# A change to a kernel

A Trainium2 kernel in raw Bass. Each change is traced through the code before it is run; then its result is given, and at the end why.

## The inputs

From the reference program:

~~~python
D_MODEL = 1024
BATCH = 1
SEQ = 256
DEPTH = 2
GRID_W = 64
CTX_LEN = 256
HEAD_DIM = 64
A_HEADS = 8
A_KV_HEADS = 2
B_HEADS = 8
NB_KH_MAX = 8
NB_KW = 16
C_HEADS = 16
C_KV_HEADS = 2
C_WINDOW = 128
Q_BLOCK = 128
D_FF = 2816
CONV_W = 3
ROPE_THETA = 10000.0
LN_EPS = 1e-5
RMS_EPS = 1e-6
NEG = -1e30
DN_ALPHA = (2 * DEPTH) ** 0.25
DN_BETA = (8 * DEPTH) ** -0.25
N_EVEN = (DEPTH + 1) // 2
N_ODD = DEPTH // 2
A_Q = A_HEADS * HEAD_DIM
A_KV = A_KV_HEADS * HEAD_DIM
B_W = B_HEADS * HEAD_DIM
EVEN_IN = A_Q + 2 * A_KV + 3 * B_W
EVEN_MIX = A_Q + B_W
C_Q = C_HEADS * HEAD_DIM
C_KV = C_KV_HEADS * HEAD_DIM
ODD_IN = C_Q + 2 * C_KV
ODD_MIX = C_Q
CHUNK = 64
EPS = 1e-6
MLA_HEADS = 6
MLA_Q_RANK = 256
MLA_KV_RANK = 128
MLA_NOPE = 64
MLA_ROPE = 32
MLA_V = 64
DIFF_HEADS = 6
DIFF_QK = 32
DIFF_V = 2 * DIFF_QK
CH_HEADS = 4
CH_HD = 64
CH_LEFT = 8
CH_BAND = (CH_LEFT + 1) * CHUNK
REL_MAX = 256
N_REL = REL_MAX + CHUNK
MLA_WIDTH = MLA_HEADS * MLA_V
DIFF_WIDTH = DIFF_HEADS * DIFF_V
def setup_inputs(seed=0):
    out = dict(first_inputs(seed))
    for name, value in second_inputs(seed + 1).items():
        if name != "x":
            out[name + "_2"] = value
    return out
def setup_inputs(seed=0):
    import zlib
    import numpy as np
    out = dict(_drawn_inputs(seed))
    spreads = {}
    factors = {'ev_q_gain': 8.0,
     'ev_k_gain': 8.0,
     'ev_rpb': 8.0,
     'od_sink': 8.0,
     'ffn_conv_b': 6.391,
     'attn_norm_2': 4.201,
     'mla_q_norm_2': 8.0,
     'mla_kv_norm_2': 6.359,
     'diff_norm_2': 32.078,
     'mla_out_norm_2': 23.999,
     'chunk_out_norm_2': 26.579,
     'ffn_norm_2': 7.429,
     'ffn_conv_b_2': 6.984,
     'final_norm_2': 26.992}
    for name, (base, spread) in spreads.items():
        noise = np.random.default_rng([zlib.crc32(name.encode()), seed]).standard_normal(out[name].shape)
        drawn = base * np.exp(spread * noise) if base else spread * noise
        out[name] = __import__('jax').numpy.asarray(drawn.astype(out[name].dtype))
    for name, factor in factors.items():
        out[name] = (out[name] * factor).astype(out[name].dtype)
    return out
~~~

## The kernel

This version passes the check below. Parts that the changes do not touch are left out, as marked.

~~~python
from contextlib import ExitStack
import numpy as np
import concourse.bass as bass
from concourse import mybir
F = mybir.dt.float32
R = mybir.dt.float32r
I32 = mybir.dt.int32
ALU = mybir.AluOpType
ACT = mybir.ActivationFunctionType
AX = mybir.AxisListType.X
ALPHA = float((2 * 2) ** 0.25)
NEG = -1e30
# ... lines 13 to 25 left out
    def up(self, *keys, by=1):
        self.n += by
        for key in keys:
            self.value[key] = self.n
        return self.sem, by
    def at(self, key):
        return self.sem, self.value.get(key, 1)
# ... lines 33 to 36 left out
        self.engine, self.seen = engine, {}
    def wait_ge(self, sem, value):
        if self.seen.get(sem, 0) < value:
            self.seen[sem] = value
            self.engine.wait_ge(sem, value)
# ... lines 42 to 109 left out
def _build(nc, T, ctx):
    def sb(name, shape, dt=F):
# ... lines 112 to 114 left out
    xh, xl = xx[:, 0, :, :], xx[:, 1, :, :]
# ... lines 116 to 121 left out
    tmp = sb("tmp", [128, 2, 512])
# ... lines 123 to 138 left out
    psum = ctx.enter_context(nc.psum_tensor("ps", [128, 4096], F))
    ps = [psum[:, 512 * i:512 * i + 512] for i in range(8)]
    S = Signals(nc, ctx)
# ... lines 142 to 150 left out
    tmp4 = tmp[:, :, :].rearrange("p a (b n) -> p (a b) n", b=2)
    def vec(name, i=0, w=None):
# ... lines 153 to 167 left out
    KV = J["ev_w_in", 2]
    SPLITS = [j for j, o in enumerate(ORDER) if o[3] == "split" and j != KV]
# ... lines 170 to 175 left out
    HOME = {KV: (10240, 12288), J["down0", 10]: (0, 2048), J["od_w_in", 4]: (4608, 6656), J["ev_w_out", 3]: (7168, 9216), J["od_w_out", 3]: (7168, 9216)}
# ... lines 177 to 201 left out
    def place_used(j):
        name = ORDER[j][0]
        if j not in HOME:
            return [(S.proj, ("use", TURNS[NTH[j] - NSPL]))] if NTH[j] >= NSPL else []
# ... lines 206 to 229 left out
        return (S.lop if j in ON_POOL and (j, half) != (J["win0", 1], 1) else S.lo).at((j, half))
# ... lines 231 to 266 left out
        return up in ("fin0", "fin1") and 1 <= f < 20
# ... lines 268 to 293 left out
    def units_of(stage):
        units = []
        for h in range(0, 16, 2):
            b_, g = stage == "ev" and h >= 8, h % 8
            for t in (0, 1, 2) if stage == "ev" else t2:
# ... lines 299 to 306 left out
                for part in range(2):
                    tq = 128 * (t + part if ctx else t)
                    k0 = 256 if ctx else 256 * part
                    for r in range(2):
                        rows_ = slice(64 * r, 64 * r + 64)
                        s.append((r, slice(256 * part, 256 * part + 256), Q[rows_, tq:tq + 128], K[rows_, k0:k0 + 256]))
                for j in range(4):
                    tq = 128 * (t + j // 2 if ctx else t)
                    kt = 2 + j % 2 if ctx else j
                    v.append((slice(tq, tq + 128), [a[:, kt, c:c + 64] for a, c in V],
                              j == 0 or ctx and j == 2, j == 3 or ctx and j == 1))
                u = dict(s=s, v=v, bank=6 + h // 2 % 2, first=t == 0, t=t, h=h, kind="",
                         maps=[(r, slice(256 * p, 256 * p + 256)) for r in range(2) for p in range(2)] if ctx else
                         [(r, slice(0, 512)) for r in range(2)],
# ... lines 321 to 336 left out
    class Att2:
        n, lag = 11, 2
        tiles = (slice(0, 128), slice(128, 384))
# ... lines 340 to 350 left out
        def rows(self, i, m):
            r = 64 * (i % 2) + 32 * m if i < 6 else 64 * m
            return slice(r, r + (32 if i < 6 else 64))
# ... lines 354 to 362 left out
    ATT = {
        "ev": Att("ev", "ev", [P4a[:, 0, :, :], P4a[:, 1, :, :], tmp[:, :, :], AR(18432, 2, 512)], [AR(2048, 2, 512), AR(6656, 2, 512)]),
# ... lines 365 to 370 left out
    def tensor_program(e, q):
# ... lines 372 to 389 left out
        def mm3(out, A, B, first, last):
            e.matmul(out, A[0], B[0], start=first, stop=False)
# ... lines 392 to 414 left out
                q.wait_ge(*S.gps.at(("adasum", 4 * j + g)))
                m = e.matmul(ps[7][32 * g:32 * g + 32, 0:256], onep[:, 3 - j:35 - j], ADA_SUM[:, j % 2, g, :],
                             start=j == 0, stop=j == 3)
            m.then_inc(*S.ada.up(("sums", j)))
            if j == 3:
                free[7] = [(S.vec, "sumrows")]
        def sums_finish():
            q.wait_ge(*S.vec.at("sumrows"))
            for f in range(2):
                m = e.transpose(ps[7][:, 128 * f:128 * f + 128], adat[:, 1, 128 * f:128 * f + 128], ident)
            m.then_inc(*S.adat.up("sums"))
            free[7] = [(S.mods, "sums")]
        def ada_finish(n):
            b, w = ada_bank(n), 2 * len(GROUPS[n])
            q.wait_ge(*S.sel.at("select"))
            wait_bank(b)
            for f in range(2):
                m = e.matmul(ps[b][:, w * f:w * f + w], adat[:, n % 2, 128 * f:128 * f + 128], select[:, 0:w],
                             start=True, stop=True)
            m.then_inc(*S.adat.up(n))
            free[b] = [(S.mods, n)]
        def features(key, tiles, ks, banks, wait):
            q.wait_ge(*S.cs.at("cs"))
            for k in ks:
                b = banks[k % len(banks)]
                for signal, at in wait(k):
                    q.wait_ge(*signal.at(at))
                wait_bank(b)
                for n_, t in enumerate(tiles):
                    m = e.transpose(ps[b][:, 128 * n_:128 * n_ + 128], XH[:, t, 128 * k:128 * k + 128], ident)
                m.then_inc(*S.tr.up((key, k)))
                BANK[key, k] = b
                if feature_kind(key) == "each":
                    free[b] = [(S.xl, (key, k))]
                else:
                    free[b] = [(S.act if by_act(key, k) else S.vec, ("feat", key, k))]
# ... lines 451 to 456 stand in the diff
            bs = {t: bank() for t in tiles}
            wait_chunk(j)
            def product(t, k):
                tk = slice(128 * t, 128 * t + 128)
                m = mm3(ps[bs[t]][:, 0:256], (xh[:, k, tk], xl[:, k, tk]), (hv[:, k, :], lv[:, k, :]), k == 0, k == 7)
                if k == 7:
                    m.then_inc(*S.proj.up((key, t), ("use", j)))
            if xkey:
                for t in tiles:
                    wait_bank(bs[t])
                for k in range(8):
                    wait_feature(xkey, k)
                    for t in tiles:
                        product(t, k)
            else:
                for t in tiles:
                    wait_bank(bs[t])
                    for k in range(8):
                        product(t, k)
                        beside(t, k)
            for t in tiles:
                BANK[key, t] = bs[t]
                if turns:
                    take_turn((key, t))
                    wait_copied(bs[t], (key, t))
            return bs
        def columns(name, i, n, key):
            j = J[name, i]
            hv, lv = (v.rearrange("p (k n) -> p k n", k=8) for v in (hi_of(j), lo_of(j)))
            wait_chunk(j)
            for f in range(2):
                b = bank()
                wait_bank(b)
                fs = slice(128 * f, 128 * f + 128)
                for k in range(8):
                    m = mm3(ps[b][:, 0:n], (hv[:, k, fs], lv[:, k, fs]), (xh[:, k, 0:n], xl[:, k, 0:n]), k == 0, k == 7)
                m.then_inc(*S.proj.up((key, f), ("use", j)))
# ... lines 494 to 496 left out
        def head_features(key, js, src, toks, wait, side=None):
# ... lines 498 to 510 left out
        def attention1(A, ready, fill=lambda i: None):
# ... lines 512 to 531 left out
            def values(i):
# ... lines 533 to 535 left out
                if u["first"]:
                    wait_bank(b)
                for j, (tk, v, first, last) in enumerate(u["v"]):
                    for m in range(2):
                        r = e.matmul(ps[b][64 * m:64 * m + 64, tk], v[m], A.PT[i % 2][:, m, 128 * j:128 * j + 128],
                                     start=first, stop=last)
# ... lines 542 to 552 left out
        def out_rows(name, nk2, ntile, xkeys, between=lambda: None):
            held = (7, 9, 10, 8) if name in HELD else (nk2 - 2, nk2 - 1)
            def mms(t, c, half):
# ... lines 556 to 558 left out
                tk = slice(128 * t, 128 * t + 128)
                ns = slice(512 * half, 512 * half + 512)
# ... lines 561 to 569 left out
            for c in range(nk2 - len(held)):
# ... lines 571 to 576 left out
                m.then_inc(*S.proj.up(("use", J[name, c])))
            for t in range(ntile):
                for half in range(2):
                    if t == ntile - 1 and half:
                        between()
                    for c in held:
# ... lines 583 to 585 left out
                        if t == ntile - 1 and half:
                            keys.append(("use", J[name, c]))
# ... lines 588 to 590 left out
        def hidden(up, f, part, g, n, ks=range(8)):
            j, b = J[up, f], 2 * (f % 3) + part
            hv, lv = (v.rearrange("p (k n) -> p k n", k=8) for v in (hi_of(j), lo_of(j)))
            fs, tk = slice(128 * part, 128 * part + 128), slice(256 * g, 256 * g + n)
# ... lines 595 to 597 left out
        def hidden_beside(up, f, part):
            j, b = J[up, f], 2 * (f % 3) + part
            hv, lv = (v.rearrange("p (k n) -> p k n", k=8) for v in (hi_of(j), lo_of(j)))
            fs = slice(128 * part, 128 * part + 128)
# ... lines 602 to 610 left out
        def by_features(up, key, g, turn=lambda k: None):
# ... lines 612 to 618 left out
                    m = hidden(up, 0, part, g, 256, [k])
                turn(k)
            return m
        def ffn(up, down, first, ngrp, ada_every=False):
            for f in range(first, NT):
                wait_chunk(J[up, f])
                if ngrp == 2 and f == NT - 1:
                    for part in range(2):
                        wait_bank(2 * (f % 3) + part)
                    for k in range(8):
                        for part in range(2):
                            m = hidden(up, f, part, 0, 256 * ngrp, [k])
                            if k == 7:
                                m.then_inc(*S.proj.up((up, f, part), ("use", J[up, f])))
                        if k == 1:
                            m.then_inc(*S.proj.up(("read", up, k)))
                for part in range(2) if ngrp == 1 or f < NT - 1 else ():
                    if part and ada_every:
                        for n_, i in ADA_AT.get(f, ()):
                            ada(n_, i)
                        if f in SUM_AT:
                            ada_sums(SUM_AT[f])
                    wait_bank(2 * (f % 3) + part)
                    m = hidden_beside(up, f, part) if in_halves(up, f) else hidden(up, f, part, 0, 256 * ngrp)
                    m.then_inc(*S.proj.up((up, f, part), ("use", J[up, f])))
                hidden_free(up, f)
                if ada_every and f in FINISH_AT:
                    ada_finish(FINISH_AT[f])
                if ada_every and f == SUM_FINISH:
                    sums_finish()
        def first_hidden(up, key, turn=lambda k: None):
            by_features(up, key, 0, turn).then_inc(*S.proj.up((up, 0, 0), (up, 0, 1), ("use", J[up, 0])))
            hidden_free(up, 0)
        bs = [bank() for _ in t4]
        def first(k, tiles=t4):
            j, half = J["ev_w_in", k // 4], k % 4 // 2
# ... lines 655 to 662 stand in the diff
                    m.then_inc(*S.proj.up(("q0", t), ("q1", t), ("use", j)))
                elif k == 3 and t == 3:
                    m.then_inc(*S.proj.up(("use", j)))
        def early_kv(k, tiles=t4):
# ... lines 667 to 679 stand in the diff
        q.wait_ge(*S.xt[0].at("xT"))
        for n in range(13):
            g = n % 4
# ... lines 683 to 693 stand in the diff
        first(2, (2,))
        ada_finish(2)
        first(2, (3,))
        for k in (3, 4, 5):
            first(k)
        early_kv(0)
# ... lines 700 to 708 stand in the diff
            first(k)
        for k in (6, 7):
            early_kv(k)
        for t in t4:
            BANK["q0", t] = BANK["q1", t] = bs[t]
            BANK["kv", t] = KV_BANK[t // 2]
            free[bs[t]] = [(S.ea, ("qk", 2 * t)), (S.ea, ("qk", 2 * t + 1))]
        for t in t2:
            free[KV_BANK[t]] = [(S.ea, ("va", 2 * t)), (S.ea, ("va", 2 * t + 1))]
        nb[0] = 0
        more = iter([(n, i) for n in (4, 5) for i in range(8)])
        count = iter(LATER)
        def ada_few():
            for _ in range(next(count)):
                ada(*next(more))
        ada_few()
        columns("ev_w_in", 3, 512, "qb0")
        ada_few()
        columns("ev_w_in", 4, 512, "qb1")
        ada_few()
        columns("ev_w_in", 5, 512, "kb0")
        ada_few()
        columns("ev_w_in", 6, 512, "kb1")
        ada_few()
        tokens("ev_w_in", 7, "vb0", t4)
        ada_finish(4)
        ada_few()
        done = [(S.vec, ("qk", 11))]
        head_features("qt", range(4), lambda t, j: QS0[:, t, 128 * j:128 * j + 128], t4, done)
        ada_few()
        head_features("kt", range(2), lambda t, j: KS[:, t, j, :, :].rearrange("p two d -> p (two d)"), t4, done)
        ada_finish(5)
        for key in [("vb0", 3), ("vb0", 2), ("kt", 1), ("kt", 0), ("qt", 3), ("qt", 2)]:
            q.wait_ge(*copied(key))
        def last_values(i):
# ... lines 744 to 759 left out
                (S.act if k >= 4 else S.vec, ("xh", l, which, t, k // 2)) for t in tiles])
# ... lines 761 to 768 left out
        by_features("up0", ("f", 0, 1), 1).then_inc(*S.proj.up(("up0", 0, 0), ("up0", 0, 1), ("use", J["up0", 0])))
        hidden_free("up0", 0)
        for part in range(2):
            hidden("up0", 1, part, 1, 256).then_inc(*S.proj.up(("up0", 1, part), ("use", J["up0", 1])))
# ... lines 773 to 825 left out
        for l in range(2):
# ... lines 827 to 833 left out
            def first_rows(t, xs, bs):
                tk = slice(128 * t, 128 * t + 128)
                for x in xs:
# ... lines 837 to 845 left out
                    if x == 7:
                        m.then_inc(*S.proj.up(((win, 0), t), *([("use", j)] if t else [])))
                    elif x == 3 and t:
                        m.then_inc(*S.proj.up(("use", j)))
                BANK[(win, 0), t] = bs[t]
                free[bs[t]] = [(side[t], ((win, 0), t))]
            def part_tokens(i, part, w, bs, key, ks=range(4)):
# ... lines 853 to 857 left out
                for k in ks:
                    x = 4 * part + k
                    for t in t2:
                        tk = slice(128 * t, 128 * t + 128)
                        m = mm3(ps[bs[t]][:, 0:w], (xh[:, x, tk], xl[:, x, tk]), (hv[:, k, :], lv[:, k, :]), x == 0, x == 7)
                        if k == 3:
                            m.then_inc(*S.proj.up((key, t), ("use", j)))
# ... lines 865 to 867 left out
            def column(i, f):
                j, b = J[win, i], bank()
                hv, lv = (v.rearrange("p (k n) -> p k n", k=8) for v in (hi_of(j), lo_of(j)))
                fs = slice(128 * f, 128 * f + 128)
# ... lines 872 to 876 left out
                m.then_inc(*S.proj.up(((win, i), f), ("use", j)))
                BANK[(win, i), f] = b
                free[b] = [(side[f], ((win, i), f))]
            def chunk_values(t):
                j, b = J[win, 9], bank()
                hv, lv = (v.rearrange("p (k n) -> p k n", k=8) for v in (hi_of(j), lo_of(j)))
                tk = slice(128 * t, 128 * t + 128)
# ... lines 884 to 887 left out
                m.then_inc(*S.proj.up(((win, 9), t), ("use", j)))
# ... lines 889 to 908 left out
            def up_queries():
# ... lines 910 to 912 left out
                for n_ in range(6):
                    b, g = bank(), 3 * (n_ % 2) + n_ // 2
                    wait_bank(b)
                    for k in range(2):
                        wait_feature(("m", l), k)
                        fs = slice(128 * g, 128 * g + 128)
                        m = mm3(ps[b][:, 0:256], (hv[:, k, fs], lv[:, k, fs]), (xh[:, k, 256:512], xl[:, k, 256:512]),
                                k == 0, k == 1)
                    m.then_inc(*S.proj.up(("uq", l, g), ("use", j)))
                    BANK["uq", l, g] = b
                    free[b] = [(side[n_ % 2], ("uq", l, g))]
            def up_keys():
# ... lines 925 to 928 left out
                for g, b in enumerate((6, 7, 4)):
                    wait_bank(b)
                    fs = slice(128 * g, 128 * g + 128)
# ... lines 932 to 935 left out
            def up_values():
                j = J[f"ukv{l}", 0]
                hv, lv = hi_of(j), lo_of(j)
                for t, b in enumerate((4, 6)):
                    wait_bank(b)
                    tk = slice(256 + 128 * t, 384 + 128 * t)
                    m = mm3(ps[b][:, 0:384], (xh[:, 2, tk], xl[:, 2, tk]), (hv[:, 384:768], lv[:, 384:768]), True, True)
                    m.then_inc(*S.proj.up(("vm", l, t), ("use", j)))
# ... lines 944 to 1023 left out
            def out(name, t, ks, first, last, c=None):
                if first:
                    for b in at[name][t]:
                        wait_bank(b)
                tk = slice(256 + 128 * t, 384 + 128 * t)
                for half in range(2):
                    ns = slice(512 * half, 512 * half + 512)
                    for k in ks:
# ... lines 1032 to 1035 left out
                        m = mm3(ps[at[name][t][half]][:, :], (xh[:, k, tk], xl[:, k, tk]), (hv[:, ns], lv[:, ns]),
                                first and k == ks[0], last and k == ks[-1])
                    used = [("use", J[f"wout{l}", c])] if half and c is not None else []
# ... lines 1039 to 1135 left out
    def copies_vb(copy, i, tiles=range(4)):
# ... lines 1137 to 1139 left out
    def copies_heads(copy, key, js, dst, ntok, scale=None, wait=()):
# ... lines 1141 to 1143 left out
    QK = []
    for i_ in range(2):
        QK += [(("qk", 2 * t + i_), f"q{i_}", t, 4, qg, [QS0[:, t, 256 * i_:256 * i_ + 256].rearrange(
            "p (h d) -> p h d", h=4)], True) for t in t4]
    QK.sort(key=lambda tile: tile[0])
    QK += [(("qk", 8 + t), "kv", t, 2, kg, [KS[:, t, :, 0, :], KS[:, t, :, 1, :]], True) for t in t4]
# ... lines 1150 to 1163 left out
    def feature_cols(key):
        if key[0] == "a":
            return slice(128 * key[2], 128 * key[2] + 128)
        g = key[2] if key[0] == "f" else key[1] if key[0] == "f1" else 0
        return slice(256 * g, 256 * g + 256)
# ... lines 1169 to 1183 left out
    def scalar_program(e, q):
        def copy(key, dst, src, ready, scale=None, wait=()):
            if SIDE.get(key, "act") != "act":
                return
            q.wait_ge(*ready[0].at(ready[1]))
            for signal, at in wait:
                q.wait_ge(*signal.at(at))
            (e.mul(dst, src, scale) if scale else e.copy(dst, src)).then_inc(*S.ea.up(key))
# ... lines 1192 to 1209 left out
        def features(key, ks=range(8), wait=()):
            for k in ks:
# ... lines 1212 to 1219 left out
                if by_act(key, k):
# ... lines 1221 to 1223 left out
                    e.activation(feature_slot(k), src, ACT.Identity, bias=s2, scale=s).then_inc(*S.act.up(("feat", key, k)))
                q.wait_ge(*(S.act if by_act(key, k) else S.vec).at(("feat", key, k)))
                e.copy(dst, feature_slot(k)).then_inc(*S.xh.up((key, k)))
        def qk(tile):
            key, bank, t, nh, _, _, norm = tile
            x, y = qk_views(key, nh)
            q.wait_ge(*S.proj.at((bank, t)))
            if key[1] >= 2:
                q.wait_ge(*S.vec.at((key[0], key[1] - 2)))
            o = ps[BANK.get((bank, t), 0)][:, 256 if bank == "q1" or bank == "kv" and t % 2 else 0:]
            e.copy(x, o[:, 0:64 * nh].rearrange("p (h d) -> p h d", h=nh)).then_inc(*S.ea.up(key))
            if norm:
                q.wait_ge(*S.ea.last())
                e.activation(y, x, ACT.Square).then_inc(*S.act.up(("sq", key)))
            if nh == 2:
                e.copy((VA if norm else VA1)[:, t, :], o[:, 128:256]).then_inc(*S.ea.up(("va" if norm else "ova", t)))
        def attention1(A, used, fill=lambda i: None, ahead=lambda i: None):
# ... lines 1241 to 1262 left out
            def mixed_high(i):
                k = A.units[i]["mix"]
                if k is not None:
                    n = 512 if key == "ev" else 256
                    q.wait_ge(*S.val.at((key, i)))
                    q.wait_ge(*S.proj.at(("use", used)))
# ... lines 1269 to 1278 left out
        def out_rows(name, nk2, before=lambda c: None):
# ... lines 1280 to 1287 left out
        def square(key, t, half, wait):
            hs = slice(512 * half, 512 * half + 512)
# ... lines 1290 to 1292 left out
        def rms_half(key):
            q.wait_ge(*S.gps.at(("rs", key, 1)))
            for q_ in (2, 3):
                w = slice(256 * q_, 256 * q_ + 256)
                e.mul(XH[:, 1, w], X[:, 1, w], cols((key, 1, "r"), 1)).then_inc(*S.act.up(("xr", *key, 1, q_)))
        def rms_first(key):
            q.wait_ge(*S.gps.at(("rs", key, 0)))
            for half in range(2):
                hs = slice(512 * half, 512 * half + 512)
# ... lines 1302 to 1330 left out
        def ffn(up, down, ngrp, conv=None, before_ring=(), wait=lambda f: (), ada_every=False):
            n = 256 * ngrp
            q.wait_ge(*S.pv.at("pv"))
            def split_act(c):
                for f in (2 * c, 2 * c + 1):
                    q.wait_ge(*S.prod.at((up, f)))
                if c >= 4 and (ngrp == 2 or c < 9):
                    q.wait_ge(*S.proj.at(("use", J[down, c - 4])))
# ... lines 1339 to 1341 left out
                else:
                    q.wait_ge(*S.proj.at(("read", up, 1) if ngrp == 2 and c == 0 else ("use", J[up, NT - 1])))
# ... lines 1344 to 1355 left out
                    for part in range(2):
                        q.wait_ge(*S.proj.at((up, f, part)))
                        e.copy(temp(up, f)[:, part, 256:512], ps[2 * (f % 3) + part][:, 256:512]).then_inc(
                            *S.act.up(("rest", up, f, part)))
                    gate(f - 1)
                for part in range(2):
                    w = [conv(i, f + NT * part) for i in range(4)]
                    q.wait_ge(*S.proj.at((up, f, part)))
                    if f >= 2:
                        q.wait_ge(*S.prod.at((up, f - 2)))
                    if in_halves(up, f):
                        q.wait_ge(*S.vec.at(("whole", up, f, part)))
                    for signal, at in wait(f):
                        q.wait_ge(*signal.at(at))
                    e.activation(temp(up, f)[:, part, 0:n], ps[2 * (f % 3) + part][:, 0:n], ACT.Identity,
                                 bias=w[3], scale=w[1 if up[0] == "u" else 2]).then_inc(*S.act.up(("tap", up, f, part)))
                if f and not in_halves(up, f):
                    gate(f - 1)
                if ada_every and f < NSUM:
                    ada_products(8 + f)
            gate(NT - 1)
            made = [0]
            def before(c):
                if ngrp == 1:
                    for n_ in ACTS_AT.get(c, ()):
                        split_act(n_)
                    return
                ahead = NT // 2 - 1 if c == NT // 2 - 3 else c + 1
                while made[0] < min(ahead, NT // 2 - 1):
                    made[0] += 1
                    split_act(made[0])
            out_rows(down, NT // 2, before)
        e.dma_start(c2[:], T["c2"]).then_inc(*S.c.up("c", by=16))
        e.dma_start(select, T["cs"][:, 796:812]).then_inc(*S.sel.up("select", by=16))
        e.dma_start(vec("ada_b"), T["pv"][:, 0:96]).then_inc(*S.bias.up("bias", by=16))
        q.wait_ge(*S.c.at("c"))
# ... lines 1392 to 1399 stand in the diff
                weights_half(SPLITS[0], 1)
            if k == 3:
                e.dma_start(cs[:, 0:796], T["cs"][:, 0:796]).then_inc(*S.cs.up("cs", by=16))
                e.dma_start(posi[:, 0:2], T["pos_tok"]).then_inc(*S.par.up("pos", by=16))
                e.dma_start(posi[:, 2:258], T["pos_row"].partition_broadcast(128)).then_inc(*S.par.up("pos", by=16))
                e.dma_start(rows[:, 0:64], T["ev_q_gain"].partition_broadcast(128)).then_inc(*S.par.up("rows", by=16))
                e.dma_start(rows[:, 64:128], T["ev_k_gain"].partition_broadcast(128)).then_inc(*S.par.up("rows", by=16))
                e.dma_start(rows[:, 128:144], T["od_sink"].partition_broadcast(128)).then_inc(*S.par.up("rows", by=16))
                e.dma_start(lams, T["lam"].partition_broadcast(128)).then_inc(*S.par.up("rows", by=16))
            if k in (3, 5):
                weights(SPLITS[1] if k == 3 else KV)
        weights(SPLITS[2])
        e.dma_start(pv[:, 96:NPV], T["pv"][:, 96:NPV]).then_inc(*S.pv.up("pv", by=16))
        q.wait_ge(*S.vec.at("angle"))
        e.activation(mr[:, 1, :, 16:32], mt[:, 0:2, 0:16], ACT.Sin).then_inc(*S.act.up("sin"))
        e.activation(mr[:, 0, :, 0:16], mt[:, 2:4, 0:16], ACT.Sin).then_inc(*S.act.up("cos"))
        q.wait_ge(*S.act.last())
        e.copy(mr[:, 0, :, 16:32], mr[:, 0, :, 0:16]).then_inc(*S.act.up("cos2"))
# ... lines 1418 to 1434 stand in the diff
        weights(after(J["ev_w_in", 5]))
        copies_kb(copy, 1)
        copies_vb(copy, 0)
        copies_heads(copy, "qt", range(4), QT0, 512, 0.125)
        copies_heads(copy, "kt", range(2), KT, 512)
        weights(after(J["ev_w_in", 6]))
        def first_weights(i):
            copies_vb(copy, 1, {1: (0, 1), 2: (2, 3)}.get(i, ()))
            if ("ev", i) in EARLY:
                weights_half(*EARLY["ev", i])
        attention1(ATT["ev"], J["ev_w_in", 8], first_weights)
        def block1_ffn(l, ngrp):
            tiles = list(range(2 * ngrp))
            name = ("ev_w_out", "od_w_out")[l]
            ffn(f"up{l}", f"down{l}", ngrp, lambda i, col: vec("conv1", 176 * l + 44 * i + col, 1),
                [("use", J["od_w_out", 3])], lambda f: [(S.vec, ("taken", name, tiles[-1], 1))] if f == 0 else
                [(S.affine, (l, 0, t)) for t in tiles] if f == 12 else (), l == 0)
        out_rows("ev_w_out", 4)
        two_halves(0, 0, "ev_w_out", ("f", 0))
        block1_ffn(0, 2)
        two_halves(0, 1, "down0", ("f1",))
        free = [(S.tr, (("f1", 1), 7))]
        for n, tiles in enumerate(QK1[0:5]):
            for tile in tiles:
                qk(tile)
            i = {0: 4, 1: 0, 3: 1}.get(n)
            if i is not None:
                weights(after(J["od_w_in", i]))
            if n == 3:
                copies_heads(copy, "okt", range(2), KT, 512)
                copies_heads(copy, "oqt", [0, 1], QT1, 256, -0.125, free)
            if n == 4:
                copies_heads(copy, "oqt", [2, 3], QT1, 256, -0.125)
        def last_queries(i):
            if i == 1:
                for tile in QK1[5]:
                    qk(tile)
# ... lines 1472 to 1489 left out
        for l in range(2):
# ... lines 1491 to 1503 left out
            for t in t2:
                q.wait_ge(*(S.ev if t else S.ea).at(((win, 0), t)))
                for g, w in enumerate((slice(0, 256), slice(256, 384))):
# ... lines 1507 to 1538 left out
            def mixed_high(i):
                k, b = A.block(i)
                if i >= 6:
                    q.wait_ge(*S.val.at((key, i)))
                    e.activation(SQ[:, i - 6, :], ps[b][:, 0:256], ACT.Square).then_inc(*S.act.up(("sq", l, i - 6)))
                    if i < 9:
                        q.wait_ge(*S.proj.at(("use", J[f"ukv{l}", 0])))
# ... lines 1546 to 1602 left out
            features(("b", l), wait=[(S.proj, ("use", J[win, 9]))])
            ffn(f"fin{l}", f"fout{l}", 1, lambda i, col: vec("conv2", 176 * l + 44 * i + col, 1),
                [("use", J[f"wout{l}", 3])], lambda f: [(S.tr, (("b", l), 7))] if f == 0 else ())
# ... lines 1606 to 1611 left out
    def vector_program(e, q):
        def copy(key, dst, src, ready, scale=None, wait=()):
            if SIDE.get(key, "dve") != "dve":
                return
            q.wait_ge(*ready[0].at(ready[1]))
            for signal, at in wait:
                q.wait_ge(*signal.at(at))
            if scale:
                e.tensor_scalar(dst, src, scale, None, ALU.mult).then_inc(*S.ev.up(key))
            else:
                e.tensor_copy(dst, src).then_inc(*S.ev.up(key))
        def weights(j):
# ... lines 1624 to 1627 left out
            for half, a, b in halves(j):
                q.wait_ge(*S.hi.at((j, half)))
                e.tensor_tensor(lo_of(j)[:, a:b], raw_of(j)[:, a:b], hi_of(j)[:, a:b].bitcast(F),
                                ALU.subtract).then_inc(*S.lo.up((j, half)))
        def weights_half(j, half):
            _, a, b = halves(j)[half]
            q.wait_ge(*S.hi.at((j, half)))
            e.tensor_tensor(lo_of(j)[:, a:b], raw_of(j)[:, a:b], hi_of(j)[:, a:b].bitcast(F),
                            ALU.subtract).then_inc(*S.lo.up((j, half)))
        def weights_quarter(j, quarter):
            a = 512 * quarter
            q.wait_ge(*S.hi.at((j, 0, quarter)))
            e.tensor_tensor(lo_of(j)[:, a:a + 512], raw_of(j)[:, a:a + 512], hi_of(j)[:, a:a + 512].bitcast(F),
                            ALU.subtract).then_inc(*S.lo.up((j, 0, quarter), (j, 0)))
# ... lines 1642 to 1669 left out
        def low(key, k):
            q.wait_ge(*S.xh.at((key, k)))
            dst, high = xl[:, k, feature_cols(key)], xh[:, k, feature_cols(key)].bitcast(F)
            if feature_kind(key) == "each":
                r = e.scalar_tensor_tensor(dst, ps[BANK.get((key, k), 0)][:, 0:feature_width(key)], feature_scales(key, k)[0], high,
                                           ALU.mult, ALU.subtract)
            else:
                r = e.tensor_tensor(dst, feature_slot(k), high, ALU.subtract)
            r.then_inc(*S.xl.up((key, k)))
        def features(key, ks=range(8)):
            for k in ks:
                if feature_kind(key) == "turns" and not by_act(key, k):
# ... lines 1682 to 1687 left out
                    e.tensor_scalar(feature_slot(k), ps[BANK.get((key, k), 0)][:, 0:256], s, s2, ALU.mult,
                                    ALU.add).then_inc(*S.vec.up(("feat", key, k)))
# ... lines 1690 to 1751 left out
        def qk(tile):
            key, bank, t, nh, gain, dst, norm = tile
            x, y = qk_views(key, nh)
            if norm:
                s = cols((key, "s"), nh)
                q.wait_ge(*S.act.at(("sq", key)))
                e.tensor_reduce(s, y, AX, ALU.add).then_inc(*S.vec.up())
                q.wait_ge(*S.vec.last())
                e.tensor_scalar(s, s, 1.0 / 64, EPS, ALU.mult, ALU.add).then_inc(*S.vec.up(("ms", key)))
            qk_rest()
            unfinished.append(tile)
        def row_stats(l, which, name, t, sides=(0, 1), wait=(), beside=lambda: None):
            bs, done = cols(("bn", l, which, t), 12), {}
            hs = [slice(0, 512), slice(512, 1024)]
# ... lines 1766 to 1794 left out
        def first_quarters(l, which, t):
            q.wait_ge(*S.gps.at(("rs", "ln", l, which, t)))
            for a in (0, 256):
                o = XH[:, t, a:a + 256]
                e.tensor_scalar(o, o, cols(("mv", l, which, t), 2)[:, 0:1], cols(("lnr", l, which, t), 1), ALU.subtract,
# ... lines 1800 to 1802 left out
        def last_rows(l, which, t):
            q.wait_ge(*S.gps.at(("rs", "ln", l, which, t)))
            for half in range(2):
                o = XH[:, t, 512 * half:512 * half + 512]
                e.tensor_scalar(o, o, cols(("mv", l, which, t), 2)[:, 0:1], cols(("lnr", l, which, t), 1), ALU.subtract,
                                ALU.mult).then_inc(*S.vec.up(("xh", l, which, t, half)))
        def two_halves(l, which, name, key, wait=()):
# ... lines 1810 to 1858 left out
        def attention1(A, fill, ahead=lambda i: None):
# ... lines 1860 to 1903 left out
            def mixed_low(i):
                k = A.units[i]["mix"]
                if k is not None:
                    n = 512 if key == "ev" else 256
                    q.wait_ge(*S.xh.at((key, k)))
                    e.tensor_tensor(xl[:, k, 0:n], ps[A.units[i]["bank"]][:, 0:n], xh[:, k, 0:n].bitcast(F),
                                    ALU.subtract).then_inc(*S.xl.up((key, k)))
# ... lines 1911 to 1919 left out
        def out_rows(name, nk2, before=lambda c: None):
# ... lines 1921 to 1924 left out
        def ffn(up, down, ngrp, conv, others, ada_every=False, spare=None):
            n = 256 * ngrp
            def split_act(c):
                q.wait_ge(*S.xh.at((down, c)))
                e.tensor_tensor(ring(c, ngrp)[1], (ACTF if ngrp == 2 else ACTF1)[:, 2 * c:2 * c + 2, 0:n], ring(c, ngrp)[0].bitcast(F),
                                ALU.subtract).then_inc(*S.xl.up((down, c)))
# ... lines 1931 to 1955 left out
                                               ALU.add).then_inc(*S.conv.up((up, f, part)))
                        q.wait_ge(*S.conv.last())
                if f >= 2 and spare:
                    next(spare, None)
                if ada_every and f + 1 in FINISH_AT:
                    ada_rows(FINISH_AT[f + 1])
                if ada_every and f + 1 == SUM_FINISH:
                    sum_rows()
            made = [0]
            def before(c):
                if ngrp == 1:
                    for n_ in ACTS_AT.get(c, ()):
                        split_act(n_)
                    return
                ahead = NT // 2 - 1 if c == NT // 2 - 3 else c + 1
                while made[0] < min(ahead, NT // 2 - 1):
                    made[0] += 1
                    split_act(made[0])
            out_rows(down, NT // 2, before)
        e.memset(silp[:], 0.0).then_inc(*S.vec.up())
        q.wait_ge(*S.vec.last())
        q.wait_ge(*S.act.at("sil"))
        e.tensor_copy(silp[:, :, 14:16], sil[:]).then_inc(*S.vec.up("sil"))
        for n in range(4):
            ada_rows(n)
            ada_mods(n)
            q.wait_ge(*S.mods.at(n))
            e.tensor_scalar(sc[:, 0, 2 * n:2 * n + 2, :], mods[:, 0, 8 + 2 * n:10 + 2 * n, :], 1.0, None,
                            ALU.add).then_inc(*S.vec.up())
            q.wait_ge(*S.vec.last())
            q.wait_ge(*S.xt[n].at("xT"))
            def feature(k):
                if k >= 2:
                    q.wait_ge(*S.xh.at(("f0", k - 2)))
                    q.wait_ge(*S.xl.at(("f0", k - 2)))
# ... lines 1991 to 2001 stand in the diff
                feature_low(0)
                feature(1)
                weights_quarter(SPLITS[0], 1)
# ... lines 2005 to 2016 stand in the diff
        weights(SPLITS[2])
        q.wait_ge(*S.par.at("rows"))
        e.tensor_copy(posf[:], posi).then_inc(*S.vec.up("posf"))
        q.wait_ge(*S.cs.at("cs"))
        q.wait_ge(*S.vec.last())
        for t in t2:
            e.tensor_scalar(mt[:, t, 0:16], inv, posf[:, t:t + 1], None, ALU.mult).then_inc(*S.vec.up())
        ang, kk = mt[:, 0:2, 0:16], mt[:, 2:4, 0:16]
        magic = float(np.float32(1.5 * 2 ** 23))
        tau = 2 * np.pi
        c1 = 6.28125
        c2_ = float(np.round((tau - c1) * 2 ** 20) / 2 ** 20)
        q.wait_ge(*S.vec.last())
        e.tensor_scalar(kk, ang, float(1 / tau), None, ALU.mult).then_inc(*S.vec.up())
        q.wait_ge(*S.vec.last())
        e.tensor_scalar(kk, kk, magic, None, ALU.add).then_inc(*S.vec.up())
        q.wait_ge(*S.vec.last())
        e.tensor_scalar(kk, kk, magic, None, ALU.subtract).then_inc(*S.vec.up())
        for cst in (c1, c2_, float(tau - c1 - c2_)):
            q.wait_ge(*S.vec.last())
            e.scalar_tensor_tensor(ang, kk, -cst, ang, ALU.mult, ALU.add).then_inc(*S.vec.up())
        q.wait_ge(*S.vec.last())
        e.tensor_scalar(ang, ang, 3.1415925, -3.1415925, ALU.min, ALU.max).then_inc(*S.vec.up())
        q.wait_ge(*S.vec.last())
        e.scalar_tensor_tensor(kk, ang, -1.0, ang, ALU.mult, ALU.max).then_inc(*S.vec.up())
        q.wait_ge(*S.vec.last())
        e.tensor_scalar(kk, kk, -1.0, float(np.pi / 2), ALU.mult, ALU.add).then_inc(*S.vec.up("angle"))
        e.tensor_scalar(less_sink, sink, -1.0, None, ALU.mult).then_inc(*S.vec.up("less"))
        lamv = lams.rearrange("p (g two d) -> p g two d", g=4, two=2)
        q.wait_ge(*S.act.at("table"))
        e.tensor_tensor(mt[:, :, :], lamv[:, :, 0, :], lamv[:, :, 1, :], ALU.mult).then_inc(*S.vec.up())
        q.wait_ge(*S.vec.last())
        e.tensor_reduce(st[:, 496:500], mt[:, :, :], AX, ALU.add).then_inc(*S.vec.up("lamsum"))
        ev = st[:, 492:496].rearrange("p (l two) -> p l two", two=2)
        q.wait_ge(*S.act.at("lamexp"))
        e.tensor_tensor(st[:, 500:502], ev[:, :, 1], ev[:, :, 0], ALU.subtract).then_inc(*S.vec.up())
        q.wait_ge(*S.vec.last())
# ... lines 2054 to 2070 stand in the diff
        weights(after(J["ev_w_in", 5]))
        qk_rest()
        ada_rows(4)
        copies_kb(copy, 1)
        copies_vb(copy, 0)
        ada_mods(4)
        copies_heads(copy, "qt", range(4), QT0, 512, 0.125)
        ada_rows(5)
        copies_heads(copy, "kt", range(2), KT, 512)
        ada_mods(5)
        weights(after(J["ev_w_in", 6]))
        def beside(i):
            copies_vb(copy, 1, {1: (0, 1), 2: (2, 3)}.get(i, ()))
            if ("ev", i - 1) in EARLY:
                weights_half(*EARLY["ev", i - 1])
        attention1(ATT["ev"], beside)
        def block1_ffn(l, ngrp):
            ffn(f"up{l}", f"down{l}", ngrp, lambda i, col: vec("conv1", 176 * l + 44 * i + col, 1), [(-1, 0), (1, 2)],
                l == 0, affines(l, 0, range(2 * ngrp), 1 + l))
        fold(1, 0, 4, 3, 0, None)
        out_rows("ev_w_out", 4)
        two_halves(0, 0, "ev_w_out", ("f", 0), [(S.val, ("ev", 23)), (S.gps, ("ev", "norm", 23))])
        block1_ffn(0, 2)
        fold(2, 1, 1, 0, 1, ("f", 0, 1))
        two_halves(0, 1, "down0", ("f1",))
        free = [(S.tr, (("f1", 1), 7))]
        spare = affines(0, 1, t2)
        for n, tiles in enumerate(QK1[0:5]):
            for tile in tiles:
                qk(tile)
            qk_rest()
            i = {0: 4, 1: 0, 3: 1}.get(n)
            if i is not None:
                weights(after(J["od_w_in", i]))
            if n == 3:
                copies_heads(copy, "okt", range(2), KT, 512)
# ... lines 2107 to 2109 left out
        def beside_od(i):
            if i == 1:
                for tile in QK1[5]:
                    qk(tile)
# ... lines 2114 to 2130 left out
        def own_rows(t, sides=(0, 1)):
# ... lines 2132 to 2134 left out
            hs = [slice(0, 512), slice(512, 1024)]
            for half in sides:
                e.scalar_tensor_tensor(X[:, t, hs[half]], XH[:, t, hs[half]], mean, LNG[:, hs[half]], ALU.subtract,
# ... lines 2138 to 2159 left out
        for l in range(2):
# ... lines 2161 to 2169 left out
            def low2(xkey, k, src, gain):
                q.wait_ge(*S.xh.at((xkey, k)))
                e.scalar_tensor_tensor(xl[:, k, 256:512], src[:, 0:256], gain, xh[:, k, 256:512].bitcast(F), ALU.mult,
                                       ALU.subtract).then_inc(*S.xl.up((xkey, k)))
            features(("a", l, 1))
            for t, ks in enumerate(A.tiles):
                e.tensor_scalar(DIST[:, ks], posf[:, 2:130 + 128 * t], posf[:, t:t + 1], None, ALU.subtract).then_inc(
# ... lines 2177 to 2203 left out
            for t in t2:
                for g, w in enumerate((slice(0, 256), slice(256, 384))):
# ... lines 2206 to 2397 left out
        def final_rows(t, half):
            hs = slice(512 * half, 512 * half + 512)
# ... lines 2400 to 2408 left out
    def gpsimd_program(e, q):
        def weights(j):
            if j is None or j not in ON_POOL:
                return
            for half, a, b in halves(j):
                q.wait_ge(*S.hi.at((j, half)))
                e.tensor_tensor(lo_of(j)[:, a:b], raw_of(j)[:, a:b], hi_of(j)[:, a:b].bitcast(F),
                                ALU.subtract).then_inc(*S.lop.up((j, half)))
        def weights_half(j, half):
            _, a, b = halves(j)[half]
            q.wait_ge(*S.hi.at((j, half)))
            e.tensor_tensor(lo_of(j)[:, a:b], raw_of(j)[:, a:b], hi_of(j)[:, a:b].bitcast(F),
                            ALU.subtract).then_inc(*S.lop.up((j, half)))
        def rsqrt(key, out, in_, n, wait, times=1.0):
# ... lines 2423 to 2452 left out
        def ada_sum(i):
# ... lines 2454 to 2459 left out
            q.wait_ge(*(S.ada.at(("sums", batch - 2)) if batch >= 2 else S.proj.at(("use", J["ev_w_out", 3]))))
            e.tensor_tensor(ADA_SUM[:, batch % 2, g, :], wv[:, 0, :], wv[:, 1, :], ALU.add).then_inc(
                *S.gps.up(("adasum", i)))
        def ffn(up, ngrp, beside=lambda f: None):
# ... lines 2464 to 2474 left out
        for key, _, _, nh, _, _, _ in QK:
            rsqrt(("rs", key), cols((key, "r"), nh), cols((key, "s"), nh), nh, ("ms", key))
        def masks(hs):
            for h in hs:
# ... lines 2479 to 2481 left out
                e.tensor_tensor(v, T_mask.unsqueeze(1).broadcast_to([128, 6, 64]), v, ALU.subtract).then_inc(
# ... lines 2483 to 2508 left out
        q.wait_ge(*S.proj.at(("use", J["od_w_in", 4])))
# ... lines 2510 to 2518 left out
        for l in range(2):
# ... lines 2520 to 2522 left out
            q.wait_ge(*S.proj.at(("use", J[win, 1])))
# ... lines 2524 to 2580 left out
    def sync_program(e, q):
# ... lines 2582 to 2596 left out
        for j, (name, i, w, kind) in enumerate(ORDER):
# ... lines 2598 to 2607 left out
            if j in (1, 3, 5, 7):
                two = slice(j - 1, j + 1)
# ... lines 2610 to 2614 left out
            elif (name, i) == ("ev_w_out", 3):
                q.wait_ge(*S.vec.at(("qk", 11)))
# ... lines 2617 to 2645 left out
        for t in t2:
            for half in range(2):
                hs = slice(512 * half, 512 * half + 512)
# ... lines 2649 to 2676 left out
def _layout(i):
    t = {}
    for l in range(2):
# ... lines 2680 to 2692 left out
        kv = i["mla_w_ukv_2"][l].reshape(128, 6, 128)
        t[f"ukv{l}"] = _chunks(np.concatenate([kv[..., 0:64].reshape(128, 384), kv[..., 64:128].reshape(128, 384)], 1), 768)
# ... lines 2695 to 2747 left out
def kernel(**inputs):
# ... lines 2749 to 2755 left out
    T["gates"] = nc.dram_tensor("gates", (6, 1024), F, kind="Internal").ap()
    T["out"] = nc.dram_tensor("out_0", (128, 2, 1024), F, kind="ExternalOutput").ap()
# ... lines 2758 to 2761 left out
~~~

## The check

Each version is built for the chip and then run in the instruction-level simulator with its race detector on. The run must end, and the outputs must be finite and agree with the reference within bounds. A version can fail by a data race, a semaphore race, a deadlock, NaN or inf, wrong values, a read of memory that it has not written, or a refusal by the build. The simulator fills memory that was never written with NaN and refuses most reads of bytes that still belong to an earlier tile.

## Change 1, to the kernel above

~~~diff
--- before.py
+++ after.py
@@ -451,6 +451,9 @@
         def wait_feature(key, k):
             q.wait_ge(*S.xh.at((key, k)))
             q.wait_ge(*S.xl.at((key, k)))
+        def wait_token_feature(k, t):
+            q.wait_ge(*S.xh.at(("f0", k, t // 2)))
+            q.wait_ge(*S.xl.at(("f0", k, t // 2)))
         def tokens(name, i, key, tiles, xkey=None, turns=True, beside=lambda t, k: None):
             j = J[name, i]
             hv, lv = (v.rearrange("p (k n) -> p k n", k=8) for v in (hi_of(j), lo_of(j)))
@@ -655,8 +658,8 @@
             hv, lv = (v.rearrange("p (k n) -> p k n", k=4)[:, k % 4, :] for v in (hi_of(j), lo_of(j)))
             q.wait_ge(*S.hi.at((j, 0, k) if k < 2 else (j, half)))
             q.wait_ge(*(S.lo.at((j, 0, k)) if k < 2 else low_done(j, half)))
-            wait_feature("f0", k)
             for t in tiles:
+                wait_token_feature(k, t)
                 tk = slice(128 * t, 128 * t + 128)
                 m = mm3(ps[bs[t]][:, :], (xh[:, k, tk], xl[:, k, tk]), (hv, lv), k == 0, k == 7)
                 if k == 7:
@@ -667,13 +670,13 @@
             hv, lv = (v.rearrange("p (k n) -> p k n", k=8)[:, k, :] for v in (hi_of(KV), lo_of(KV)))
             q.wait_ge(*S.hi.at((KV, k // 4)))
             q.wait_ge(*low_done(KV, k // 4))
-            wait_feature("f0", k)
             for t in tiles:
+                wait_token_feature(k, t)
                 tk = slice(128 * t, 128 * t + 128)
                 out = ps[KV_BANK[t // 2]][:, 256 * (t % 2):256 * (t % 2) + 256]
                 m = mm3(out, (xh[:, k, tk], xl[:, k, tk]), (hv, lv), k == 0 and t % 2 == 0, k == 7 and t % 2 == 1)
-                if k == 7:
-                    m.then_inc(*S.proj.up(("kv", t), ("use", KV)))
+                if k == 7 and t % 2:
+                    m.then_inc(*S.proj.up(("kv", t - 1), ("kv", t), ("use", KV)))
         ada(0, 0)
         ada(0, 1)
         ada_finish(0)
@@ -683,11 +686,11 @@
             e.matmul(ps[0][32 * g:32 * g + 32, 0:256], silp[:, n % 8, 14:46], XT[:, n // 4 % 2, 0:256], start=True, stop=True)
         first(0)
         ada(1, 0)
-        first(1, (0, 1))
+        first(1, (0,))
         ada(1, 1)
-        first(1, (2,))
+        first(1, (1,))
         ada_finish(1)
-        first(1, (3,))
+        first(1, (2, 3))
         ada(2, 0)
         first(2, (0, 1))
         ada(2, 1)
@@ -700,9 +703,9 @@
         ada(3, 0)
         early_kv(1)
         ada(3, 1)
-        early_kv(2, (0, 1))
+        early_kv(2, (0,))
         ada_finish(3)
-        early_kv(2, (2, 3))
+        early_kv(2, (1, 2, 3))
         for k in (3, 4, 5):
             early_kv(k)
         for k in (6, 7):
@@ -1392,8 +1395,10 @@
         e.activation(sil[:], c2[:].rearrange("p (k v) -> p k v", v=2), ACT.Silu).then_inc(*S.act.up("sil"))
         weights_quarter(SPLITS[0], 0)
         for k in range(8):
-            q.wait_ge(*S.vec.at(("feat", "f0", k)))
-            e.copy(xh[:, k, :], tmp[:, k % 2, :]).then_inc(*S.xh.up(("f0", k)))
+            for g in range(2):
+                w = slice(256 * g, 256 * g + 256)
+                q.wait_ge(*S.vec.at(("feat", "f0", k, g)))
+                e.copy(xh[:, k, w], tmp[:, k % 2, w]).then_inc(*S.xh.up(("f0", k, g), ("f0", k)))
             if k == 0:
                 weights_quarter(SPLITS[0], 1)
             elif k == 1:
@@ -1418,17 +1423,13 @@
         e.mul(mr[:, 1, :, 0:16], mr[:, 1, :, 16:32], -1.0).then_inc(*S.act.up("table"))
         q.wait_ge(*S.vec.at("lamsum"))
         e.activation(st[:, 492:496], st[:, 496:500], ACT.Exp).then_inc(*S.act.up("lamexp"))
-        for tile in QK[0:2]:
+        for tile in QK[0:4]:
             qk(tile)
         weights(after(J["ev_w_in", 1]))
-        for tile in QK[2:4]:
+        for tile in QK[4:12]:
             qk(tile)
         copies_qb(copy, 0)
-        for tile in QK[4:8]:
-            qk(tile)
         weights(after(J["ev_w_in", 3]))
-        for tile in QK[8:12]:
-            qk(tile)
         copies_qb(copy, 1)
         weights(after(J["ev_w_in", 4]))
         copies_kb(copy, 0)
@@ -1991,11 +1992,13 @@
                 for g in range(2):
                     w = slice(256 * g, 256 * g + 256)
                     e.tensor_scalar(tmp[:, k % 2, w], XT[:, k, w], sc[:, 0, k, g:g + 1], mods[:, 0, k, g:g + 1],
-                                    ALU.mult, ALU.add).then_inc(*S.vec.up(("feat", "f0", k)))
+                                    ALU.mult, ALU.add).then_inc(*S.vec.up(("feat", "f0", k, g)))
             def feature_low(k):
-                q.wait_ge(*S.xh.at(("f0", k)))
-                e.tensor_tensor(xl[:, k, :], tmp[:, k % 2, :], xh[:, k, :].bitcast(F), ALU.subtract).then_inc(
-                    *S.xl.up(("f0", k)))
+                for g in range(2):
+                    w = slice(256 * g, 256 * g + 256)
+                    q.wait_ge(*S.xh.at(("f0", k, g)))
+                    e.tensor_tensor(xl[:, k, w], tmp[:, k % 2, w], xh[:, k, w].bitcast(F), ALU.subtract).then_inc(
+                        *S.xl.up(("f0", k, g), ("f0", k)))
             if n == 0:
                 feature(0)
                 weights_quarter(SPLITS[0], 0)
@@ -2005,12 +2008,12 @@
                 feature_low(1)
                 weights_half(SPLITS[0], 1)
                 continue
-            for k in (2 * n, 2 * n + 1):
-                feature(k)
+            feature(2 * n)
             if n == 2:
                 weights_half(SPLITS[1], 0)
-            for k in (2 * n, 2 * n + 1):
-                feature_low(k)
+            feature_low(2 * n)
+            feature(2 * n + 1)
+            feature_low(2 * n + 1)
             if n == 2:
                 weights_half(SPLITS[1], 1)
                 weights(KV)
@@ -2054,17 +2057,13 @@
         for l in range(2):
             e.tensor_scalar(st[:, 500 + l:501 + l], st[:, 500 + l:501 + l], -lam_init[l], None, ALU.add).then_inc(
                 *S.vec.up("lam"))
-        for tile in QK[0:2]:
+        for tile in QK[0:4]:
             qk(tile)
         weights(after(J["ev_w_in", 1]))
-        for tile in QK[2:4]:
+        for tile in QK[4:12]:
             qk(tile)
         copies_qb(copy, 0)
-        for tile in QK[4:8]:
-            qk(tile)
         weights(after(J["ev_w_in", 3]))
-        for tile in QK[8:12]:
-            qk(tile)
         copies_qb(copy, 1)
         weights(after(J["ev_w_in", 4]))
         copies_kb(copy, 0)
~~~

### Trace

1. The diff, hunk by hunk.
- `wait_token_feature(k, t)`: new TensorE waits on `S.xh`, `S.xl` keys `("f0", k, t // 2)`.
- `first`, `early_kv`: the wait moves into the tile loop; `S.proj` keys `("kv", t)` are raised only at odd t; PSUM `KV_BANK[t // 2]`.
- TensorE order: `first(1)` and `early_kv(2)` are split differently around `ada` and `ada_finish`.
- ScalarE: the `xh` copy is split into 256-column halves, waiting on `("feat", "f0", k, g)`.
- ScalarE and VectorE: the `qk` tiles move ahead of `copies_qb(copy, 0)`.
- VectorE: `feature` keys gain g; `feature_low` is split in halves; the order becomes feature, low, feature, low.

2. Key names. `at` returns `self.value.get(key, 1)` for an unknown key, so a lost key weakens a wait silently. `("f0", k)` is still raised on `S.xh` and `S.xl` by both halves, and `up` overwrites it, so it ends at the g=1 count. `("feat", "f0", k)` is no longer raised. Its printed reader was the ScalarE loop, which now uses the g key. `free[b]` in the TensorE `features` uses `("feat", key, k)` for other keys. How values reach programs built earlier is in left-out lines.

3. Data chain of a half. VectorE writes `tmp[:, k % 2, w]` and raises `("feat", "f0", k, g)`. ScalarE waits on it, writes `xh[:, k, w]` and raises `("f0", k, g)`. `feature_low` waits on that and writes `xl[:, k, w]`. Its read of `tmp` follows VectorE's own write through the ScalarE round trip. Token tile t reads columns 128t..128t+128: t=0,1 lie in 0:256 (g=0), and t=2,3 lie in 256:512 (g=1). That matches `t // 2`, so both operands are written before the first matmul reads them. Engines and memories of the operands are unchanged.

4. Reuse of `tmp`. Does `feature(k)` overwrite slot k % 2 too early? It waits on `S.xh.at(("f0", k - 2))` and `S.xl.at(("f0", k - 2))`. For k=2, relative to the start, `S.xh` counts k=0 as 1, 2 and the key holds 2. The Trainium skill, "PSUM — Partial Sum Buffer", states that the ScalarE and VectorE queues are strict FIFO and that an increment attached to an instruction fires at its completion. The wait therefore asks for both increments, covering both halves. For k=7 it waits on k=5's g=1, which `feature_low(5)` issues in trip n=2.

5. Early deadlock? VectorE trip n=2 runs `feature(4)`, `weights_half(SPLITS[1], 0)`, `feature_low(4)`, `feature(5)`, `feature_low(5)`, `weights_half(SPLITS[1], 1)`, `weights(KV)`. ScalarE issues `weights(SPLITS[1])` at k=3, before it waits on feature 4. It issues `weights(KV)` at k=5, after `feature(5)`. TensorE runs `ada_finish(1)` after `first(1, (1,))`, which needs features 0 and 1 and the weight quarters of trip n=0. `ada_finish(3)` follows `early_kv(2, (0,))`, which needs KV weights from trip n=2. Each wait is met by something issued earlier.

6. Accumulation in the KV bank. `start` is set only for `k == 0 and t % 2 == 0`. `early_kv(0)` runs tiles in order, so t=0 clears the bank's bits and t=1 overwrites columns 256:512. `early_kv(2, (0,))` then `(1, 2, 3)` only add. The `ada_finish` bank is in left-out lines, but it already stood inside this group. At k=7 the increment on t=1 covers `("kv", 0)` and `("kv", 1)`. The Trainium skill, "TensorE: Matmul & The Clock Gate", says matmuls complete in program order, so this wait is stricter than before. `("use", KV)` ends at t=3.

7. The QK order. After the sort, index i has key `("qk", i)`: 0..7 are q0/q1 of t = i // 2, and 8..11 are kv. ScalarE `qk(i)` waits on `S.proj (bank, t)` and, for i ≥ 2, on `S.vec ("qk", i - 2)`. VectorE's `qk(i)` calls `qk_rest()` before appending tile i. The `qk_rest` body is left out; on the printed lines it finishes tile i−1 inside `qk(i)`. ScalarE `qk(3)` thus needs VectorE `qk(2)`, which needs `("sq", 2)`. ScalarE `qk(11)` needs VectorE `qk(10)`. Both engines hold the same order, with `weights(after(...))` after index 3 on both, so the chain advances.

8. Do the new QK waits cycle through TensorE? All `("q0", t)`, `("q1", t)` and `("kv", t)` are raised in `first(7)` and `early_kv(7)`, before `columns`. After `nb[0] = 0`, `columns("ev_w_in", 3)` waits on banks freed by `("qk", 2t)`, `("qk", 2t + 1)`. ScalarE raises these without needing TensorE again. `free[KV_BANK[t]]` needs `("va", ·)`, now raised earlier. `weights(after(J["ev_w_in", 1]))` moves behind two more tiles that depend on TensorE only through `first(7)`. `weights(after(J["ev_w_in", 3]))` still follows `copies_qb(copy, 0)`. No printed wait points back to a later instruction.

9. PSUM collisions. ScalarE reads `bs[t]` at index 2t after `("q0", t)` at k=7, the last write to that bank. It reads `KV_BANK[0]` at index 8 after t=1's last matmul; TensorE then writes only `KV_BANK[1]` or banks guarded by `wait_bank`. `copies_qb` may be split between ScalarE and VectorE by `SIDE`, and each copy keeps its own `ready` wait. Formerly ScalarE could wait on t=0 alone while t=1 wrote the same bank. The hunk removes that exposure now that index 8 comes sooner.

10. Moved neighbours. `copies_qb(copy, 0)` now comes after `qk(4..11)` instead of before. If its destination overlapped the `qk_views` scratch, the order would matter, but both definitions are left out. In the printed lines, its source banks are held by `free` until the copy's key is raised, and the delay only postpones TensorE. On VectorE tile 11 stays unfinished until the later `qk_rest()`, which the diff leaves in place. `done = [(S.vec, ("qk", 11))]` still guards `head_features`.

11. Writes after reads on `xh` and `xl`. The finer wait lets TensorE read `xh[:, k, 0:256]` while ScalarE writes `xh[:, k, 256:512]`. The bytes are disjoint. Later readers `columns` and `tokens` read all 512 columns, and TensorE has by then waited on g=1 for every k through tiles 2 and 3 of `first(k)`.

12. Weighing. No certain fault was found in the printed lines. The riskiest new access is TensorE's read of `xh`/`xl` halves while the other half is written; `wait_token_feature(k, t)` with `t // 2` closes it. Next is ScalarE's earlier read of `KV_BANK`, closed by the `k == 7 and t % 2` increment. The remaining doubt lies in the unprinted `copies_qb` and `qk_views` placement. The version is expected to pass.

Verdict before the run: it passes the check (chance of passing: 80 in 100).

### Result

The version passed the check. It also gave the right result on a Trainium2 chip.

## Why change 1 passed

A near version failed with a data race:

~~~text
PsumBankConflict: PSUM bank conflict (core 0): Activation READ(ps) and the earlier PE WRITE(ps) both use PSUM bank 5, partitions 0-31, and nothing orders them: the earlier instruction is PE instruction #271 and engine Activation is only synchronized with PE instructions through #268.
Prior Instruction I-380 :  PE Matmult out=[dt.float32@ps_set+2816:[[4096, 128], [1, 256]]] in=[dt.float32r@home_set+12032:[[18688, 128], [1, 256]], dt.float32r@xx_set+7808:[[8192, 128], [1, 128]]] start_tensor_calc=False stop_tensor_calc=True tile_size=(128, 128) tile_position=(0, 0)  update:S[s_proj]++1
[cut]
~~~

From that version to this one:

~~~diff
--- before.py
+++ after.py
@@ -676,6 +676,6 @@
                 out = ps[KV_BANK[t // 2]][:, 256 * (t % 2):256 * (t % 2) + 256]
                 m = mm3(out, (xh[:, k, tk], xl[:, k, tk]), (hv, lv), k == 0 and t % 2 == 0, k == 7 and t % 2 == 1)
-                if k == 7:
-                    m.then_inc(*S.proj.up(("kv", t), ("use", KV)))
+                if k == 7 and t % 2:
+                    m.then_inc(*S.proj.up(("kv", t - 1), ("kv", t), ("use", KV)))
         ada(0, 0)
         ada(0, 1)
~~~

The weakest place is ScalarE's read of a KV bank. In `early_kv`, tiles t=0,1 share `ps[KV_BANK[t // 2]]`, at columns 0:256 and 256:512, and t=2,3 share the other bank. ScalarE's `qk` waits on TensorE only through `S.proj.at((bank, t))` before copying from PSUM; its other wait, on `S.vec`, is for an earlier tile. The Trainium skill, "PSUM — Partial Sum Buffer", gives the rule: two engines must be kept apart per bank × quadrant, even on disjoint columns; a collision raises an error and can corrupt the read.

`if k == 7 and t % 2:` with keys `("kv", t - 1), ("kv", t)` closes it: the even tile's key is raised by the odd tile's last matmul, the final write of the group.

The near version kept `if k == 7:`. Its message agrees with the skill: I-380 writes `ps_set+2816`, which is 5 × 512 + 256, the upper half of bank 5, with `stop_tensor_calc=True`, so an odd tile at k=7. ScalarE was synchronized only through #268, three instructions before #271, likely one `mm3`: the even tile's increment. The reader is likely that tile's `qk` copy.

The starting kernel had the same weak line, but `copies_qb(copy, 0)` stood before `QK[8:12]` and likely waited on a later `columns` increment. The change moved that copy behind the kv tiles.

The trace in hindsight. The forecast was right. Steps 6 and 9 decided it: the odd-tile increment covers both halves of the KV bank. Step 9 is false in "Formerly ScalarE could wait on t=0 alone while t=1 wrote the same bank": the starting kernel passed the race check, and `copies_qb(copy, 0)` preceded `QK[8:12]`, likely carrying a later TensorE wait; the exposure arises with the reorder. Step 12 ranked the `xh`/`xl` halves above the KV read, whereas the near version failed on the KV read. Steps 2, 6, 7 and 10 rested on left-out lines: key lookup, the `ada_finish` bank, `qk_rest`, the `copies_qb` and `qk_views` placement. Step 10 also credits "the printed lines" with holding the source banks of `copies_qb` by `free`, but the end of `columns`, where that would stand, is left out. The pass settles these for the check; the chip run gave the right result.

To carry over. When a reader of PSUM is moved earlier on its engine, list the waits it used to inherit from the instructions it passed, and check that its own wait covers the last matmul into the whole bank × quadrant, not only its columns.
